# Start of the projection phase: order of the first piece's matmuls on TensorE and the place of one weight split on ScalarE

A Trainium2 kernel in raw Bass, reviewed for correctness before it was run.

## The reference

~~~python
import jax, jax.numpy as jnp
from jax import lax
import numpy as np
D_MODEL = 1024
BATCH = 1
SEQ = 256
DEPTH = 1
DEC_BATCH = 8
DEC_SEQ = 8
PAST_LEN = 2048
PAGE_SIZE = 128
LRU_WIDTH = D_MODEL
LRU_HEADS = 16
LRU_BLOCK = LRU_WIDTH // LRU_HEADS
LRU_C = 8.0
CONV_A_WIDTH = 4
SC_WIDTH = D_MODEL
CONV_B_WIDTH = 3
IN_WIDTH = 2 * LRU_WIDTH + 3 * SC_WIDTH + 2 * D_MODEL
N_EXPERTS = 32
TOP_K = 4
D_FF = D_MODEL
SWIGLU_LIMIT = 7.0
SWIGLU_ALPHA = 1.702
MOE_BLOCK = 128
LN_EPS = 1e-5
DEEPNORM_ALPHA = (2.0 * DEPTH) ** 0.25
DEEPNORM_BETA = (8.0 * DEPTH) ** -0.25
kernel_name = "hawk_shortconv_moe_deepnorm_step"
def layernorm(x, g, b):
    xf = x.astype(jnp.float32)
    mu = jnp.mean(xf, axis=-1, keepdims=True)
    var = jnp.mean(jnp.square(xf - mu), axis=-1, keepdims=True)
    y = (xf - mu) * lax.rsqrt(var + LN_EPS) * g.astype(jnp.float32) + b.astype(jnp.float32)
    return y.astype(x.dtype)
def causal_dwconv(x, buf, w):
    width = w.shape[0]
    s = x.shape[1]
    xp = jnp.concatenate([buf.astype(x.dtype), x], axis=1)
    y = xp[:, 0:s] * w[0]
    for k in range(1, width):
        y = y + xp[:, k:k + s] * w[k]
    return y, xp[:, -(width - 1):]
def rglru(x, wa, ba, wx, bx, lam, h0):
    bsz, s, _ = x.shape
    xb = x.reshape(bsz, s, LRU_HEADS, LRU_BLOCK)
    r = jax.nn.sigmoid((jnp.einsum("bshi,hij->bshj", xb, wa).reshape(bsz, s, LRU_WIDTH) + ba).astype(jnp.float32))
    i = jax.nn.sigmoid((jnp.einsum("bshi,hij->bshj", xb, wx).reshape(bsz, s, LRU_WIDTH) + bx).astype(jnp.float32))
    log_a = -LRU_C * r * jax.nn.softplus(-lam.astype(jnp.float32))
    a = jnp.exp(log_a)
    b = jnp.sqrt(-jnp.expm1(2.0 * log_a)) * (i * x.astype(jnp.float32))
    b = b.at[:, 0].add(a[:, 0] * h0.astype(jnp.float32))
    def combine(left, right):
        a_l, b_l = left
        a_r, b_r = right
        return a_l * a_r, a_r * b_l + b_r
    _, h = lax.associative_scan(combine, (a, b), axis=1)
    return h.astype(x.dtype), h[:, -1].astype(x.dtype)
def moe_ffn(x, router_w, router_b, w_gu, b_gu, w_down, b_down):
    bsz, s, d = x.shape
    t = bsz * s
    x2 = x.reshape(t, d)
    logits = x2.astype(jnp.float32) @ router_w.astype(jnp.float32) + router_b.astype(jnp.float32)
    top_vals, top_idx = lax.top_k(logits, TOP_K)
    gates = jax.nn.softmax(top_vals, axis=-1).astype(x.dtype)
    n_assign = t * TOP_K
    flat_e = top_idx.reshape(n_assign).astype(jnp.int32)
    flat_tok = jnp.repeat(jnp.arange(t, dtype=jnp.int32), TOP_K)
    flat_w = gates.reshape(n_assign)
    order = jnp.argsort(flat_e)
    sorted_e = flat_e[order]
    counts = jnp.zeros((N_EXPERTS,), jnp.int32).at[flat_e].add(1)
    padded = (counts + MOE_BLOCK - 1) // MOE_BLOCK * MOE_BLOCK
    start = jnp.cumsum(counts) - counts
    end_pad = jnp.cumsum(padded)
    start_pad = end_pad - padded
    dest = start_pad[sorted_e] + jnp.arange(n_assign, dtype=jnp.int32) - start[sorted_e]
    n_blocks = -(-n_assign // MOE_BLOCK) + N_EXPERTS
    n_rows = n_blocks * MOE_BLOCK
    row_tok = jnp.full((n_rows,), t, jnp.int32).at[dest].set(flat_tok[order])
    row_w = jnp.zeros((n_rows,), x.dtype).at[dest].set(flat_w[order])
    block_e = jnp.minimum(
        jnp.searchsorted(end_pad, jnp.arange(n_blocks, dtype=jnp.int32) * MOE_BLOCK, side="right"),
        N_EXPERTS - 1)
    x_rows = jnp.concatenate([x2, jnp.zeros((1, d), x.dtype)], axis=0)[row_tok]
    x_rows = x_rows.reshape(n_blocks, MOE_BLOCK, d)
    def expert_block(args):
        xb, e = args
        gu = xb @ w_gu[e] + b_gu[e]
        gate = jnp.minimum(gu[:, :D_FF], SWIGLU_LIMIT)
        up = jnp.clip(gu[:, D_FF:], -SWIGLU_LIMIT, SWIGLU_LIMIT)
        h = (up + 1.0) * (gate * jax.nn.sigmoid(SWIGLU_ALPHA * gate))
        return h @ w_down[e] + b_down[e]
    y_rows = lax.map(expert_block, (x_rows, block_e)).reshape(n_rows, d)
    y = jax.ops.segment_sum(y_rows * row_w[:, None], row_tok, num_segments=t + 1)[:t]
    return y.reshape(bsz, s, d)
def hybrid_layer(x, h0, conv_a_buf, sc_buf, w_in, b_in, conv_a_w, conv_a_b, lru_wa, lru_ba, lru_wx, lru_bx,
                 lru_lambda, conv_b_w, w_out, ln1_g, ln1_b, router_w, router_b, w_gu, b_gu, w_down, b_down,
                 ln2_g, ln2_b):
    proj = x @ w_in + b_in
    splits = [LRU_WIDTH, 2 * LRU_WIDTH, 2 * LRU_WIDTH + SC_WIDTH, 2 * LRU_WIDTH + 2 * SC_WIDTH,
              2 * LRU_WIDTH + 3 * SC_WIDTH, 2 * LRU_WIDTH + 3 * SC_WIDTH + D_MODEL]
    xa, ga, b_gate, c_gate, v_sc, m_a, m_b = jnp.split(proj, splits, axis=-1)
    xa_c, conv_a_new = causal_dwconv(xa, conv_a_buf, conv_a_w)
    h, h_last = rglru(xa_c + conv_a_b, lru_wa, lru_ba, lru_wx, lru_bx, lru_lambda, h0)
    y_a = h * jax.nn.gelu(ga)
    u_c, sc_new = causal_dwconv(c_gate * v_sc, sc_buf, conv_b_w)
    y_b = b_gate * u_c
    mixed = (jax.nn.sigmoid(m_a) * y_a + jax.nn.sigmoid(m_b) * y_b) @ w_out
    x = layernorm(DEEPNORM_ALPHA * x + mixed, ln1_g, ln1_b)
    x = layernorm(DEEPNORM_ALPHA * x + moe_ffn(x, router_w, router_b, w_gu, b_gu, w_down, b_down), ln2_g, ln2_b)
    return x, h_last, conv_a_new, sc_new
def setup_inputs(seed: int = 0) -> dict:
    key = jax.random.key(seed)
    ks = jax.random.split(key, 26)
    nrm = lambda k, shape, scale: scale * jax.random.normal(k, shape, jnp.float32)
    u = jax.random.uniform(ks[9], (DEPTH, LRU_WIDTH), jnp.float32, 0.9, 0.999)
    a0 = u ** (1.0 / LRU_C)
    lru_lambda = jnp.log(a0) - jnp.log1p(-a0)
    return {
        "x_prompt": nrm(ks[0], (BATCH, SEQ, D_MODEL), 1.0),
        "x_sample": nrm(ks[1], (DEC_BATCH, DEC_SEQ, D_MODEL), 1.0),
        "state_rglru_h": nrm(ks[2], (DEPTH, DEC_BATCH, LRU_WIDTH), 0.5),
        "state_rglru_conv": nrm(ks[3], (DEPTH, DEC_BATCH, CONV_A_WIDTH - 1, LRU_WIDTH), 1.0),
        "state_shortconv": nrm(ks[4], (DEPTH, DEC_BATCH, CONV_B_WIDTH - 1, SC_WIDTH), 1.0),
        "w_in": nrm(ks[5], (DEPTH, D_MODEL, IN_WIDTH), D_MODEL ** -0.5),
        "b_in": nrm(ks[6], (DEPTH, IN_WIDTH), 0.02),
        "conv_a_w": nrm(ks[7], (DEPTH, CONV_A_WIDTH, LRU_WIDTH), CONV_A_WIDTH ** -0.5),
        "conv_a_b": nrm(ks[8], (DEPTH, LRU_WIDTH), 0.02),
        "lru_wa": nrm(ks[10], (DEPTH, LRU_HEADS, LRU_BLOCK, LRU_BLOCK), LRU_BLOCK ** -0.5),
        "lru_ba": nrm(ks[11], (DEPTH, LRU_WIDTH), 0.02),
        "lru_wx": nrm(ks[12], (DEPTH, LRU_HEADS, LRU_BLOCK, LRU_BLOCK), LRU_BLOCK ** -0.5),
        "lru_bx": nrm(ks[13], (DEPTH, LRU_WIDTH), 0.02),
        "lru_lambda": lru_lambda,
        "conv_b_w": nrm(ks[14], (DEPTH, CONV_B_WIDTH, SC_WIDTH), CONV_B_WIDTH ** -0.5),
        "w_out": nrm(ks[15], (DEPTH, D_MODEL, D_MODEL), DEEPNORM_BETA * D_MODEL ** -0.5),
        "ln1_g": 1.0 + nrm(ks[16], (DEPTH, D_MODEL), 0.02),
        "ln1_b": nrm(ks[17], (DEPTH, D_MODEL), 0.02),
        "router_w": nrm(ks[18], (DEPTH, D_MODEL, N_EXPERTS), D_MODEL ** -0.5),
        "router_b": nrm(ks[19], (DEPTH, N_EXPERTS), 0.01),
        "w_gu": nrm(ks[20], (DEPTH, N_EXPERTS, D_MODEL, 2 * D_FF), D_MODEL ** -0.5),
        "b_gu": nrm(ks[21], (DEPTH, N_EXPERTS, 2 * D_FF), 0.02),
        "w_down": nrm(ks[22], (DEPTH, N_EXPERTS, D_FF, D_MODEL), DEEPNORM_BETA * D_FF ** -0.5),
        "b_down": nrm(ks[23], (DEPTH, N_EXPERTS, D_MODEL), 0.02),
        "ln2_g": 1.0 + nrm(ks[24], (DEPTH, D_MODEL), 0.02),
        "ln2_b": nrm(ks[25], (DEPTH, D_MODEL), 0.02),
    }
def reference(x_prompt, x_sample, state_rglru_h, state_rglru_conv, state_shortconv, w_in, b_in, conv_a_w,
              conv_a_b, lru_wa, lru_ba, lru_wx, lru_bx, lru_lambda, conv_b_w, w_out, ln1_g, ln1_b, router_w,
              router_b, w_gu, b_gu, w_down, b_down, ln2_g, ln2_b):
    xp, xs = x_prompt, x_sample
    bp = x_prompt.shape[0]
    hp_l, cp_l, sp_l, hs_l, cs_l, ss_l = [], [], [], [], [], []
    for l in range(DEPTH):
        params = (w_in[l], b_in[l], conv_a_w[l], conv_a_b[l], lru_wa[l], lru_ba[l], lru_wx[l], lru_bx[l],
                  lru_lambda[l], conv_b_w[l], w_out[l], ln1_g[l], ln1_b[l], router_w[l], router_b[l],
                  w_gu[l], b_gu[l], w_down[l], b_down[l], ln2_g[l], ln2_b[l])
        h0 = jnp.zeros((bp, LRU_WIDTH), xp.dtype)
        ca0 = jnp.zeros((bp, CONV_A_WIDTH - 1, LRU_WIDTH), xp.dtype)
        cb0 = jnp.zeros((bp, CONV_B_WIDTH - 1, SC_WIDTH), xp.dtype)
        xp, hp, cp, sp = hybrid_layer(xp, h0, ca0, cb0, *params)
        xs, hs, cs, ss = hybrid_layer(xs, state_rglru_h[l], state_rglru_conv[l], state_shortconv[l], *params)
        hp_l.append(hp); cp_l.append(cp); sp_l.append(sp)
        hs_l.append(hs); cs_l.append(cs); ss_l.append(ss)
    return (xp, xs, jnp.stack(hp_l), jnp.stack(cp_l), jnp.stack(sp_l), jnp.stack(hs_l), jnp.stack(cs_l),
            jnp.stack(ss_l))
_drawn_inputs = setup_inputs
def setup_inputs(seed=0):
    import zlib
    import numpy as np
    out = dict(_drawn_inputs(seed))
    spreads = {}
    factors = {'lru_ba': 8.0,
     'lru_bx': 7.129,
     'router_b': 3.084,
     'b_gu': 8.0,
     'b_down': 6.379,
     'ln2_g': 2.85,
     'ln2_b': 2.807}
    for name, (base, spread) in spreads.items():
        noise = np.random.default_rng([zlib.crc32(name.encode()), seed]).standard_normal(out[name].shape)
        drawn = base * np.exp(spread * noise) if base else spread * noise
        out[name] = __import__('jax').numpy.asarray(drawn.astype(out[name].dtype))
    for name, factor in factors.items():
        out[name] = (out[name] * factor).astype(out[name].dtype)
    return out
~~~

## The kernel before

This version passed the check below.

Parts that the change does not touch are left out, as marked.

~~~python
from contextlib import ExitStack
import concourse.bass as bass
from concourse import mybir
P = 128
D = 1024
KC = D // P
SEQ, DB, DS = 256, 8, 8
NS = DB * DS
T = SEQ + NS
TILES = [(0, P), (P, P), (2 * P, NS)]
IN_W = 7 * D
NP = 7 * KC
RING = 4
SLOTS, UNITS = 11, 6
HALVED = (0, 1, 2, 4, 10)
SLOT_OF = (2, 0, 1, 4, 3, 5, 6, 7, 8, 9, 10)
FREED, SPLIT = SLOTS, SLOTS + 4
WIDE = 4 * D
LOOP = 14
ALONE = (0, LOOP, LOOP + 2)
AHEAD, FIRST_X = 3, 3
NE, TOPK, FF = 32, 4, 1024
ROWS = 64
MAX_EXTRA = T * TOPK // ROWS
NB = (T + ROWS - 1) // ROWS
HALF = 512
ALPHA = 2.0 ** 0.25
EPS = 1e-5
LIMIT, SW_ALPHA = 7.0, 1.702
XA, GA, BG, CG, V, MA, MB = range(7)
ORDER = [XA, CG, V, GA, BG, MA, MB]
CAW, CAB, LBA, LBX, LAM, CBW, BIN = 0, 32, 40, 48, 56, 64, 88
NPRM = BIN + 7 * KC
ALU = mybir.AluOpType
ACT = mybir.ActivationFunctionType
AX_X = mybir.AxisListType.X
# ... lines 37 to 41 left out
XB, TB, CB = 2, 3, (4, 6, 4)
NEXT_LAST = ((1, 6), (0, 4), (2, 2))
LAST_SUMS = ((1, 6), (0, 4), (2, 0))
T_ORDER = (2, 0, 1)
XT_BANK = {2: 5, 0: 0, 1: 2}
LG_BANK = {2: 4, 0: 5, 1: 0}
PREV, LIST = LOOP - 1, 24
LOWEST, HIGHEST = -3.0e38, 3.0e38
# ... lines 50 to 56 left out
def hybrid_layer(nc, x_prompt, x_sample, state_h, state_conv, state_sc, w_in, b_in, conv_a_w,
# ... lines 58 to 62 left out
    with ctx:
        def sb(name, shape, dt=F32):
            return ctx.enter_context(nc.sbuf_tensor(name, shape, dt))
        def sem(name):
            return ctx.enter_context(nc.semaphore(name))
        base = -(-nc.sbuf_base // 32) * 32
        size = (nc.sbuf_usable_end - base) // 32 * 32
        ctx.enter_context(nc.sbuf_tensor("arena", [P, size // 4], F32))
        slot = 4 * WIDE
        XT, X1 = SLOTS * slot, SLOTS * slot + 12 * D
        MID = X1 + 12 * D
        MID_SIZE = 10 * D
# ... lines 75 to 84 left out
        ring = place("ring", [P, 2 * SLOTS, WIDE // 2], 0)
        raw = place("raw", [P, RING, KC, P], 8 * slot)
        w_hi = place("w_hi", [P, RING, KC, P], 9 * slot, F32R)
        w_lo = place("w_lo", [P, RING, KC, P], 4 * slot, F32R)
        dsm = place("dsm", [P, 2 * D], 7 * slot + 8 * D)
        bias_raw = place("bias_raw", [P, 3 * HALF], 2 * slot)[:, :]
# ... lines 91 to 108 left out
        st_rows = x1[:, 2, :]
        x_hi = place("x_hi", [P, KC, T], 6 * slot, F32R)
        x_lo = place("x_lo", [P, KC, T], 6 * slot + 10 * D, F32R)
        ln_b = place("ln_b", [P, D], 7 * slot)[:, :]
        ln_g = place("ln_g", [P, D], 7 * slot + 4 * D)[:, :]
# ... lines 114 to 140 left out
        PS = ctx.enter_context(nc.psum_tensor("PS", [P, 8, HALF], F32))
# ... lines 142 to 187 left out
        prm_in, st_in, wab_in, misc_in, ln_in = (sem(n) for n in
                                                 ("prm_in", "st_in", "wab_in", "misc_in", "ln_in"))
        raw_in = [sem(f"raw_in{j}") for j in range(RING)]
        hi_ok, lo_ok = sem("hi_ok"), sem("lo_ok")
        wout_in = [sem(f"wout_in{j}") for j in range(4)]
        bias_in, bias_hi, bias_ok = sem("bias_in"), sem("bias_hi"), sem("bias_ok")
# ... lines 194 to 198 left out
        x_turned, prm_turned, st_turned = sem("x_turned"), sem("prm_turned"), sem("st_turned")
        proj_done, proj_taken = sem("proj_done"), sem("proj_taken")
        gates_done, gates_taken = sem("gates_done"), sem("gates_taken")
        wcur_ok = sem("wcur_ok")
        prm_ok = sem("prm_ok")
        xa_free, cv_free, xc_ok, block_ok = sem("xa_free"), sem("cv_free"), sem("xc_ok"), sem("block_ok")
        t_ok, sq_ok = sem("t_ok"), sem("sq_ok")
        xlo_ok = sem("xlo_ok")
        wout_done, shifted = sem("wout_done"), sem("shifted")
        mixhi_ok, mixlo_ok, outhi_ok, outlo_ok = (sem(n) for n in ("mixhi_ok", "mixlo_ok", "outhi_ok", "outlo_ok"))
# ... lines 209 to 233 left out
        HALF_K = KC // 2
# ... lines 235 to 238 left out
        def half_of(n, h):
            if n == 0:
                return ring[:, 5 + h, :]
            if n == 4 and h == 0:
                return x_tok[:, 0:2, :].rearrange("p a n -> p (a n)")
            return ring[:, 2 * SLOT_OF[n % SLOTS] + h, :]
# ... lines 245 to 252 left out
        def placed(n):
# ... lines 254 to 256 left out
            n -= UNITS * (NE - 2)
            return (NE - 2 + n // 4, n % 4) if n < 8 else (NE - 2 + (n - 8) // 2, 4 + n % 2)
        def landed(n, it):
            twice = 2 if (n - UNITS * LOOP) % SLOTS < 2 * UNITS - SLOTS else 1
            return it * (16 * twice) + 16 * (n // SLOTS + 1 + (n % SLOTS in HALVED))
        def rows_in(i):
            return i + 1 if i < LOOP + 2 else i + 2
        @block.sync
        def _(sp):
            def load_piece(q):
                if q >= RING:
                    sp.wait_ge(lo_ok, q - RING + 1)
                col = ORDER[q % 7] * D + (q // 7) * P
                sp.dma_start(raw[:, q % RING], win_v[:, :, col:col + P]).then_inc(raw_in[q % RING], 16)
            def rows_of_unit(n, e):
                first, u = placed(n)
                e = ds(first if e is None else e, 1)
                if u < 4:
                    return 2, w_gu[0, e, 2 * u * P:2 * (u + 1) * P, :].rearrange("a (p j) n -> p (a j) n", j=2)
# ... lines 276 to 291 left out
            for src, n in ((conv_a_w, 32), (conv_a_b, 8), (lru_ba, 8), (lru_bx, 8), (lru_lambda, 8), (conv_b_w, 24)):
                v = src[0] if n > 8 else src
                sp.dma_start(vrows[rows:rows + n, 0, :], v.rearrange("a (c p) -> (a c) p", p=P)).then_inc(prm_in, 16)
                rows += n
# ... lines 296 to 301 left out
            sp.wait_ge(zero_ok, 1)
            for a, w in enumerate((lru_wa, lru_wx)):
                for j in range(2):
                    sp.dma_start(wab[64 * j:64 * j + 64, a, :, 64 * j:64 * j + 64],
# ... lines 306 to 315 left out
            def load_out(j):
                sp.dma_start(out_rows(j), wout_v[:, 2 * j:2 * j + 2, :]).then_inc(wout_in[j], 16)
            for q in range(7, NP):
                load_piece(q)
                if q % 4 == 3 and 7 <= q < 7 + 4 * (KC + 2):
                    k = (q - 7) // 4
                    if k == 6:
# ... lines 323 to 325 left out
                    elif k < KC:
                        load_out(k - 6)
                    else:
                        load_half(10, k - KC).then_inc(unit_in[10], 16)
            sp.dma_start(rw[:, :, :], router_w[0].rearrange("(k p) e -> p k e", p=P)).then_inc(misc_in, 16)
            sp.dma_start(rb[:, 0:NE], router_b[0:1, :].to_broadcast([P, NE])).then_inc(misc_in, 16)
            sp.dma_start(ln_g, ln1_g[0:1, :].to_broadcast([P, D])).then_inc(ln_in, 16)
            for j in range(2, 4):
                sp.wait_ge(lo_ok, NP - 6 + 2 * j)
                load_out(j)
            sp.wait_ge(proj_done, NP)
            sp.dma_start(ln_b, ln1_b[0:1, :].to_broadcast([P, D])).then_inc(ln_in, 16)
            load_unit(6)
# ... lines 339 to 352 left out
            for n in range(SLOTS, UNITS * (LOOP + 2)):
# ... lines 354 to 357 left out
                elif n == SPLIT:
                    load_half(n, 1).then_inc(unit_in[4], 16)
                else:
                    load_unit(n)
            sp.wait_ge(items_ok, 1)
            n_loop = sp.value_load(pairs[0:1, 0:1], min_val=1, max_val=1 + MAX_EXTRA // 2)
            n_more = sp.value_load(pairs[0:1, 1:2], min_val=0, max_val=MAX_EXTRA // 2)
            with sp.If(n_loop > 1):
                with sp.Fori(1, n_loop) as it:
                    for s in range(2):
                        e = sp.value_load(items[0:1, 0, ds(2 * it + (s + 1), 1)], min_val=0, max_val=NE - 1)
                        for u in range(UNITS):
                            j = UNITS * s + u
                            before = (j - SLOTS if j >= SLOTS else
                                      j - 2 * UNITS if j >= 2 * UNITS - SLOTS else j + SLOTS - 2 * UNITS)
                            sp.wait_ge(used, it * (2 * UNITS) + (UNITS * LOOP + before + 1))
                            load_unit(UNITS * LOOP + j, e)
# ... lines 375 to 383 left out
            sp.dma_start(ln2b, ln2_b[0:1, :].to_broadcast([P, D])).then_inc(ln2_in, 16)
            for q, (t, _) in enumerate(LAST_SUMS):
                t0, n = TILES[t]
                sp.wait_ge(out_ok, q + 1)
                dst = y_prompt[0, t0:t0 + n, :] if t < 2 else y_sample.rearrange("b s d -> (b s) d")
                sp.dma_start(dst, x1[0:n, t, :]).then_inc(out_sem, 16)
            sp.wait_ge(out_sem, 48)
        @block.gpsimd
        def _(pool):
            pool.memset(ident[:, :], 0.0).then_inc(pool_own, 1)
            pool.memset(upper[:, :], 1.0).then_inc(pool_own, 1)
            pool.memset(ones[:, :], 1.0).then_inc(const_ok, 1)
            pool.wait_ge(pool_own, 2)
            pool.affine_select(out=ident[:, :], in_=ident[:, :], compare_op=ALU.not_equal, fill=1.0,
                               base=0, pattern=[[-1, P]], channel_multiplier=1).then_inc(const_ok, 1)
            pool.affine_select(out=upper[:, :], in_=upper[:, :], compare_op=ALU.is_gt, fill=0.0,
                               base=0, pattern=[[1, P]], channel_multiplier=-1).then_inc(const_ok, 1)
            pool.memset(wab, 0.0).then_inc(zero_ok, 1)
            pool.memset(rb[:, NE:], 0.0).then_inc(pad_ok, 1)
            pool.iota(iota, pattern=[[1, ROWS]], base=1, channel_multiplier=0,
                      allow_small_or_imprecise_dtypes=True).then_inc(const_ok, 1)
            pool.iota(row_no[:, :], pattern=[[0, 1]], base=0, channel_multiplier=1,
                      allow_small_or_imprecise_dtypes=True).then_inc(const_ok, 1)
        @block.scalar
        def _(act):
            def split_high(q):
                act.wait_ge(raw_in[q % RING], 16 * (q // RING + 1))
                if q >= RING:
                    act.wait_ge(proj_done, q - RING + 1)
                act.activation(w_hi[:, q % RING], raw[:, q % RING], ACT.Copy).then_inc(hi_ok, 1)
            act.dma_start(x_tok[0:NS, 2, :], x_sample.rearrange("b s d -> (b s) d")).then_inc(x_in[2], 16)
            for k in range(KC):
                if k == FIRST_X:
                    split_high(0)
                act.wait_ge(x_turned, k + 1)
                act.activation(x_hi[:, k, :], PS[:, k, 0:T], ACT.Copy).then_inc(proj_taken, 1)
            for q in range(1, AHEAD):
                split_high(q)
            act.wait_ge(prm_turned, 1)
            act.activation(prm, PS[:, 6, 0:NPRM], ACT.Copy).then_inc(gates_taken, 1)
            act.wait_ge(st_turned, 1)
            act.activation(stT, PS[:, 7, 0:KC * 48].rearrange("p (k r) -> p k r", k=KC), ACT.Copy)\
               .then_inc(gates_taken, 1)
            split_high(AHEAD)
            act.wait_ge(prm_ok, 1)
            act.activation(spt[:, 0, :], spt[:, 1, :], ACT.Exp, scale=-1.0).then_inc(prm_ok, 1)
            for q in range(NP):
                c, j = q // 7, q % 7
                m = ORDER[j]
                bias = prm[:, BIN + m * KC + c:BIN + m * KC + c + 1]
                if 0 < q < NP - AHEAD:
                    split_high(q + AHEAD)
                if q == 5:
                    act.wait_ge(prm_ok, 3)
                if q == 8:
                    act.wait_ge(bias_in, 128)
                    act.activation(bias4[:, :, :].rearrange("p b n -> p (b n)"), bias_raw, ACT.Copy)\
                       .then_inc(bias_hi, 1)
                act.wait_ge(proj_done, q + 1)
                ps = PS[:, j % 6, 0:T]
                if m == XA:
                    act.wait_ge(xa_free, c + 1)
                    act.activation(xa_p[:, 3:259], pr(ps), ACT.Identity, bias=bias)
                    act.activation(xa_s[:, :, 3:11], sm(ps), ACT.Identity, bias=bias).then_inc(proj_taken, 1)
                elif m in (CG, V, BG):
                    if m == CG:
                        act.wait_ge(block_ok, c + 1)
                    act.activation({CG: cgt, V: vt, BG: bgt}[m], ps, ACT.Identity, bias=bias).then_inc(proj_taken, 1)
                elif m == GA:
                    act.activation(gel, ps, ACT.Gelu_apprx_tanh, bias=bias).then_inc(proj_taken, 1)
                else:
                    dst, o = (tma, c) if m == MA else (tmb, KC + c)
                    act.activation(dst, ps, ACT.Tanh, bias=bhalf[:, o:o + 1], scale=0.5).then_inc(proj_taken, 1)
                if j == 6:
                    act.wait_ge(gates_done, 2 * c + 2)
                    act.activation(ti, PS[:, 7, 0:T], ACT.Tanh, bias=ghalf[:, KC + c:KC + c + 1], scale=0.5)\
                       .then_inc(gates_taken, 1)
                    act.activation(tr, PS[:, 6, 0:T], ACT.Tanh, bias=ghalf[:, c:c + 1], scale=0.5)\
                       .then_inc(gates_taken, 1)
                    act.wait_ge(gates_taken, 2 * c + 4)
                    act.activation(tr, tr, ACT.Tanh, bias=sp2[:, c:c + 1], scale=sp2[:, c:c + 1]).then_inc(t_ok, 1)
                    act.wait_ge(t_ok, c + 1)
                    act.activation(sq, tr, ACT.Sqrt).then_inc(sq_ok, 1)
            def turned(q):
                t0, n = TILES[T_ORDER[q]]
                act.wait_ge(x1_turned, q + 1)
                b = XT_BANK[T_ORDER[q]]
                if n == P:
                    src = PS[:, b:b + 2, :].rearrange("p a (k m) -> p (a k) m", m=P)
                else:
                    src = PS[:, b, :].rearrange("p (k m) -> p k m", m=n)
                act.activation(xT[:, :, t0:t0 + n], src, ACT.Copy).then_inc(x1T_ok, 1)
            act.wait_ge(wcur_ok, KC)
            act.wait_ge(block_ok, HALF_K + 1)
            for t in range(2):
                act.activation(mix_s[:, t, 0], mix_of(t), ACT.Copy).then_inc(mixhi_ok, 1)
            act.wait_ge(proj_done, NP)
            for k in range(HALF_K):
                act.wait_ge(wout_in[k // 2], 16)
                act.activation(out_hi[:, k, :], out_rows(k // 2)[:, k % 2, :], ACT.Copy).then_inc(outhi_ok, 1)
            act.wait_ge(wout_done, 1)
            act.activation(x1[0:NS, 2, HALF:D], PS[64:64 + NS, 4, :], ACT.Copy).then_inc(shifted, 1)
            for q, t in enumerate(T_ORDER):
                n = TILES[t][1]
                act.wait_ge(var_ok, q + 1)
                act.activation(mv[0:n, t, 3:4], mv[0:n, t, 2:3], ACT.Sqrt).then_inc(std_ok, 1)
                if q == 1:
                    turned(0)
            turned(1)
            t0, n = TILES[T_ORDER[2]]
            for h in range(2):
                act.wait_ge(x1_turned, 3 + h)
                act.activation(xT[:, 4 * h:4 * h + 4, t0:t0 + n],
                               PS[:, XT_BANK[T_ORDER[2]] + h, :].rearrange("p (k m) -> p k m", m=n), ACT.Copy)\
                   .then_inc(x1T_ok, 1)
            act.wait_ge(so_turned, 1)
            act.activation(so_rows.rearrange("r (a n) -> r a n", a=2), PS[0:54, 6:8, :], ACT.Copy)\
               .then_inc(so_ok, 1)
            act.wait_ge(top_ok, 3)
            act.activation(ek, ek, ACT.Exp).then_inc(exp_ok, 1)
            def take_xg(count):
                act.wait_ge(xg_done, count)
                act.activation(xg_sb, PS[:, XB, :], ACT.Copy).then_inc(xg_ok, 1)
            def take_xgT(count):
                act.wait_ge(tx_done, count)
                act.activation(xgT_f, PS[:, TB, :], ACT.Copy).then_inc(xgT_ok, 1)
            take_xg(1)
            take_xgT(1)
            act.wait_ge(pos_turned, 1)
# ... lines 513 to 555 left out
            for missing, bank in ((2, XB), (0, 1)):
                act.wait_ge(used, 2 * UNITS * n_more + (UNITS * NE - missing))
                for a in range(2):
                    act.activation(y_rows(a, 0), PS[64 * a:64 * a + 64, bank, :], ACT.Copy).then_inc(yhi_ok, 1)
            for q, (t, _) in enumerate(LAST_SUMS):
                n = TILES[t][1]
                act.wait_ge(sum_ok, q + 1)
                act.activation(mean[0:n, t:t + 1], total[0:n, t:t + 1], ACT.Copy, scale=-1.0 / D).then_inc(mean_ok, 1)
                act.wait_ge(mean_ok, q + 1)
                act.activation(squares[0:n, :], y_acc[0:n, t, :], ACT.Square, bias=mean[0:n, t:t + 1],
                               accum_out=square[0:n, t:t + 1]).then_inc(square_ok, 1)
            act.wait_ge(spread2_ok, 1)
            act.activation(root, spread, ACT.Sqrt).then_inc(root_ok, 1)
            act.wait_ge(so_out, 96)
        @block.tensor
        def _(pe):
            mm = pe.matmul
            def keep_warm(n, bank):
                for _ in range(n):
                    mm(PS[:, bank, :], ones_r[:, :], bias4[:, 0, :], start=True, stop=True)
            def keep_busy(n, bank):
                for _ in range(n):
                    mm(PS[:, bank, 0:P], ones[:, :], ones[:, :], start=True, stop=True)
            pe.wait_ge(const_ok, 1)
            keep_busy(12, 7)
            pe.wait_ge(const_ok, 5)
            def turn_tokens(t, k):
                t0, n = TILES[t]
                return pe.transpose(PS[:, k, t0:t0 + n], x_tok[0:n, t, k * P:(k + 1) * P], ident[0:n, 0:n])
            pe.wait_ge(x_in[0], 16)
            for k in range(KC):
                turn_tokens(0, k)
            pe.wait_ge(x_in[2], 16)
            pe.wait_ge(x_in[1], 16)
            for k in range(KC):
                turn_tokens(2, k)
                turn_tokens(1, k).then_inc(x_turned, 1)
            def turn_rows():
                pe.wait_ge(prm_in, 112)
                pe.transpose(PS[:, 6, 0:BIN], vrows[0:BIN, 0, :], ident[0:BIN, 0:BIN])
                pe.transpose(PS[:, 6, BIN:NPRM], vrows[0:7 * KC, 1, :], ident[0:7 * KC, 0:7 * KC])\
                  .then_inc(prm_turned, 1)
                pe.wait_ge(st_in, 48)
                for k in range(KC):
                    last = pe.transpose(PS[:, 7, k * 48:(k + 1) * 48], st_rows[0:48, k * P:(k + 1) * P],
                                        ident[0:48, 0:48])
                last.then_inc(st_turned, 1)
            for q in range(NP):
                c, j = q // 7, q % 7
                pe.wait_ge(lo_ok, q + 1)
                if q > 0:
                    pe.wait_ge(proj_taken, 7 * c + {0: 8, 6: 9}.get(j, j + 2))
                for k in range(KC):
                    if q == 0:
                        pe.wait_ge(xlo_ok, k + 1)
                    for n, (w, x) in enumerate(((w_hi, x_hi), (w_hi, x_lo), (w_lo, x_hi))):
                        last = mm(PS[:, j % 6, 0:T], w[:, q % RING, k, :], x[:, k, :],
                                  start=(k == 0 and n == 0), stop=(k == KC - 1 and n == 2))
                last.then_inc(proj_done, 1)
                if q == 0:
                    turn_rows()
                if j == 6:
                    pe.wait_ge(wcur_ok, c + 1)
                    pe.wait_ge(xc_ok, c + 1)
                    pe.wait_ge(gates_taken, 2 * c + 2)
                    for a in range(2):
                        mm(PS[:, 6 + a, 0:T], wcur[:, a, :], xc, start=True, stop=True).then_inc(gates_done, 1)
            pe.wait_ge(proj_taken, KC + 7 * KC)
            def project(t, a, ks):
                t0, n = TILES[t]
                out = PS[64 * a:64 * a + n, 4, :] if t == 2 else PS[0:n, 2 * t + a, :]
                first, final = {2: (0, KC - 1), 0: (HALF_K, -1), 1: (-1, KC - 1)}[t]
                for k in ks:
                    last = mm(out, mixT[:, k, t0:t0 + n], out_rows(k // 2)[:, k % 2, a * HALF:(a + 1) * HALF],
                              start=(k == first), stop=(k == final))
                return last
            def project_split(t, a):
                cols = slice(a * HALF, (a + 1) * HALF)
                for k in range(HALF_K):
                    pe.wait_ge(outlo_ok, k + 1)
                    for n, (x, w) in enumerate(((0, out_hi[:, k, :]), (1, out_hi[:, k, :]), (0, out_lo(k)))):
                        last = mm(PS[:, 2 * t + a, :], mix_s[:, t, x, k, :], w[:, cols],
                                  start=(t == 1 and k == 0 and n == 0), stop=(t == 0 and k == HALF_K - 1 and n == 2))
                return last
            for k in range(KC - 1):
                pe.wait_ge(block_ok, k + 2)
                pe.wait_ge(wout_in[k // 2], 16)
                for a in range(2):
                    last = project(2, a, [k])
                if k == HALF_K - 1:
                    last.then_inc(first_read, 1)
            project(0, 0, range(HALF_K, KC - 1))
            pe.wait_ge(block_ok, KC + 1)
            for a in range(2):
                last = project(2, a, [KC - 1])
            last.then_inc(wout_done, 1)
            project(0, 0, [KC - 1])
            project(0, 1, range(HALF_K, KC))
            pe.wait_ge(mixlo_ok, 1)
            for a in range(2):
                project_split(0, a).then_inc(wout_done, 1)
            pe.wait_ge(mixlo_ok, 2)
            for a in range(2):
# ... lines 659 to 662 left out
            def turn_x1(q, half=None):
                n = TILES[T_ORDER[q]][1]
                pe.wait_ge(x1_ok, q + 1 + (half or 0))
                for k in range(KC) if half is None else range(4 * half, 4 * half + 4):
                    b = XT_BANK[T_ORDER[q]] + (k * n) // HALF
                    o = (k * n) % HALF
                    last = pe.transpose(PS[:, b, o:o + n], x1[0:n, T_ORDER[q], k * P:(k + 1) * P], ident[0:n, 0:n])
                last.then_inc(x1_turned, 1)
            def logits(q):
                t = T_ORDER[q]
                t0, n = TILES[t]
                out = PS[0:n, LG_BANK[t], t * NE:(t + 2) * NE]
                mm(out, ones[0:1, 0:n], rb[0:1, :], start=True, stop=False)
                pe.wait_ge(x1T_ok, q + 1)
                for k in range(KC):
                    if q == 2 and k == KC // 2:
                        pe.wait_ge(x1T_ok, q + 2)
                    blocks = min(2, KC - k)
                    last = mm(out[:, 0:blocks * NE], xT[:, k, t0:t0 + n],
                              rw[:, k:k + blocks, :].rearrange("p a e -> p (a e)"), start=False, stop=(k == KC - 1))
                return last
# ... lines 684 to 699 left out
            pe.wait_ge(mask_ok, 1)
            mm(PS[:, 5, 0:3 * NE], upper_r[:, :], mask[:, :, :].rearrange("p t e -> p (t e)"), start=True, stop=False)
            mm(PS[:, 5, NE:3 * NE], ones_r[:, :], mask[:, 0:2, :].rearrange("p t e -> p (t e)"),
               start=False, stop=False)
            mm(PS[:, 5, 2 * NE:3 * NE], ones_r[:, :], mask[:, 0, :], start=False, stop=True).then_inc(rank_done, 1)
            for t in range(3):
                last = mm(PS[:, 4, 3 * NE:4 * NE], ones_r[:, :], mask[:, t, :], start=(t == 0), stop=(t == 2))
            last.then_inc(cnt_done, 1)
            keep_warm(3, 1)
            pe.wait_ge(so_ok, 1)
            def gather(count):
                pe.wait_ge(oh_ok, count)
                for t, (t0, n) in enumerate(TILES):
                    for a in range(2):
                        last = mm(PS[64 * a:64 * a + 64, XB, :], onehot[0:n, t, :],
                                  x1[0:n, t, a * HALF:(a + 1) * HALF], start=(t == 0), stop=(t == 2))
                last.then_inc(xg_done, 1)
# ... lines 717 to 726 left out
            def combine(t, par, bank):
                t0, n = TILES[t]
                for a in range(2):
                    last = mm(PS[0:n, bank + a, :], onehotT[:, par, t0:t0 + n], ys[:, a, :], start=True, stop=True)
                last.then_inc(c_done, 1)
            gather(1)
            def turn_tables():
                pe.wait_ge(pos_ok, 1)
                for t, (t0, n) in enumerate(TILES):
                    last = pe.transpose(PS[:, 6, t0:t0 + n], pos4[0:n, t], ident[0:n, 0:n])
                last.then_inc(pos_turned, 1)
                pe.wait_ge(tab_ok, 1)
                for a in range(2):
                    last = mm(PS[0:1, 5, 128 + a * NE:128 + (a + 1) * NE], tabc[:, a:a + 1], ident[:, 0:NE],
                              start=True, stop=True)
                last.then_inc(tab_done, 1)
# ... lines 743 to 751 left out
            def add_bias(par):
                for b in range(2):
                    mm(PS[:, b, :], chosen(par), bias4[:, b, :], start=True, stop=False)
            def add_down_bias(par, bank):
                mm(PS[:, bank, :], chosen(par), bias4[:, 2, :], start=True, stop=False)
            def one_expert(i, it):
                s, n = i % 2, UNITS * i
# ... lines 759 to 767 left out
                for u in range(4):
                    if i == 0 and u == 2:
                        turn_tables()
                    w = unit(n + u, it)
                    for j in range(2):
                        for b in range(2):
                            for a in range(2):
                                last = mm(PS[64 * a:64 * a + 64, b, :], xgT[:, 2 * (u % 2) + j, u // 2, :],
                                          w[2 * j + b][:, a * HALF:(a + 1) * HALF],
                                          start=False, stop=(u == 3 and j == 1))
                    last.then_inc(used, 1)
                if i == 0:
                    pe.wait_ge(posT_ok, 1)
                mm(PS[:, TB, 0:T], chosen(s), posT4[:, :], start=True, stop=True).then_inc(spread_done, 1)
                if i > 0:
                    pe.wait_ge(ylo_ok, 2 * it + i)
# ... lines 784 to 805 left out
                for u in range(2):
                    w = unit(n + 4 + u, it)
                    for j in range(4):
                        for a in range(2):
                            last = mm(PS[64 * a:64 * a + 64, XB, :], hT[:, j, u, :],
                                      w[j][:, a * HALF:(a + 1) * HALF],
                                      start=False, stop=(u == 1 and j == 3))
                    last.then_inc(used, 1)
            for i in range(LOOP):
# ... lines 815 to 827 left out
            def gate_up(n):
                for u in range(4):
                    w = unit(n + u, n_more)
                    for j in range(2):
                        for b in range(2):
                            for a in range(2):
                                last = mm(PS[64 * a:64 * a + 64, b, :], xgT[:, 2 * (u % 2) + j, u // 2, :],
                                          w[2 * j + b][:, a * HALF:(a + 1) * HALF],
                                          start=False, stop=(u == 3 and j == 1))
                    last.then_inc(used, 1)
            def spread(s):
                mm(PS[:, TB, 0:T], chosen(s), posT4[:, :], start=True, stop=True).then_inc(spread_done, 1)
            def down(w, h, u, rows, bank):
                for j in rows:
                    for a in range(2):
                        last = mm(PS[64 * a:64 * a + 64, bank, :], h[:, j, u, :],
                                  w[j][:, a * HALF:(a + 1) * HALF], start=False, stop=(u == 1 and j == 3))
                return last
            i, n, twice = NE - 1, UNITS * (NE - 2), 2 * n_more
# ... lines 847 to 875 left out
            for u in range(2):
                w = rows_at(n + 10 + u)
                for half in range(2):
                    pe.wait_ge(last_in[2 * u + half], 16)
                    last = down(w, hT_last, u, (2 * half, 2 * half + 1), 1)
                    if u == 0 and half == 1:
                        pe.wait_ge(ylo_ok, twice + i)
                        pe.wait_ge(c_taken, 6 * n_more + 3 * i)
                        for t, bank in NEXT_LAST:
                            combine(t, 0, bank)
                last.then_inc(used, 1)
            for q, (t, bank) in enumerate(LAST_SUMS):
                pe.wait_ge(c_taken, 6 * n_more + (3 * i + q + 1))
            for a in range(2):
                pe.wait_ge(ylo_ok, 2 * n_more + (NE + a))
                for t, bank in LAST_SUMS:
                    t0, n = TILES[t]
                    last = mm(PS[0:n, bank + a, :], onehotT[:, 1, t0:t0 + n], ys[:, a, :], start=True, stop=True)
                    if a == 1:
                        last.then_inc(c_done, 1)
        @block.vector
        def _(dve):
# ... lines 898 to 900 left out
            def split_low(q):
                dve.wait_ge(hi_ok, q + 1)
                dve.tensor_tensor(w_lo[:, q % RING], raw[:, q % RING], w_hi[:, q % RING].bitcast(F32),
                                  ALU.subtract).then_inc(lo_ok, 1)
            dve.wait_ge(const_ok, 3)
            dve.tensor_copy(upper_r[:, :], upper[:, :])
            dve.tensor_copy(ones_r[:, :], ones[:, :]).then_inc(consts_r, 1)
            for k in range(KC):
                if k == FIRST_X:
                    split_low(0)
                dve.wait_ge(proj_taken, k + 1)
                dve.tensor_tensor(x_lo[:, k, :], PS[:, k, 0:T], x_hi[:, k, :].bitcast(F32), ALU.subtract)\
                   .then_inc(xlo_ok, 1)
            for q in range(1, AHEAD):
                split_low(q)
            dve.wait_ge(gates_taken, 1)
# ... lines 917 to 922 left out
            link(dve.tensor_scalar(sp2, q, 0.0, None, ALU.max))
            split_low(AHEAD)
            dve.wait_ge(prm_ok, 2)
            link(dve.tensor_scalar(s1, ez, 2.0, None, ALU.add))
# ... lines 927 to 948 left out
            for c in range(KC):
                def ahead(j):
                    if 7 * c + j < NP:
                        split_low(7 * c + j)
                def taken(j):
                    dve.wait_ge(proj_taken, c * 7 + (KC + j))
                def state(lo, n):
                    return stT[:, ds(c, 1), lo:lo + n].rearrange("p a r -> p (a r)")
# ... lines 957 to 1020 left out
            def normalise(t, n, src, count, g, b):
                link(dve.bn_aggr(mv[0:n, t, 0:2], stat[0:n, t, :, :]))
                dve.tensor_scalar(mv[0:n, t, 2:3], mv[0:n, t, 1:2], (4 if count < 3 else 1) * EPS, None, ALU.add)\
                   .then_inc(var_ok, 1)
                dve.wait_ge(var_ok, count + 1)
# ... lines 1026 to 1061 left out
            dve.wait_ge(ln_in, 32)
            for q, t in enumerate(T_ORDER):
                n = TILES[t][1]
                if q == 2:
                    constants()
                for h in range(2):
                    dve.wait_ge(wout_done, {2: 1, 0: 3, 1: 4 + h}[t])
                    cols = slice(h * HALF, (h + 1) * HALF)
                    if t == 2 and h == 1:
                        dve.wait_ge(shifted, 1)
                        mixed = x1[0:n, t, cols]
                    else:
                        mixed = PS[0:n, 2 * t + h, :]
                    link(stt(x1[0:n, t, cols], x_tok[0:n, t, cols], 2 * ALPHA, mixed, ALU.mult, ALU.add))
                    statistics(t, n, halves(x1[0:n, t, :]), h)
                normalise(t, n, halves(x1[0:n, t, :]), q, ln_g, ln_b).then_inc(x1_ok, 1)
            dve.wait_ge(x1_ok, 4)
            for q, t in enumerate(T_ORDER):
                n = TILES[t][1]
                dve.wait_ge(lg_done, q + 1)
# ... lines 1082 to 1098 left out
            def pick(par, e, b=None):
                for t in range(3):
                    if b is None:
                        last = dve.tensor_scalar(onehot[:, t, :], iota, posm[:, t, e:e + 1], None, ALU.is_equal)
                    else:
                        last = dve.tensor_scalar(onehot[:, t, :], iota, shift[:, ds(b, 1)], posm[:, t, ds(e, 1)],
                                                 ALU.add, ALU.is_equal)
# ... lines 1106 to 1158 left out
            def one_expert(i, it, before, row, following):
                s = i % 2
                if i > 0 and i != LOOP + 2:
                    low_part(2 * it + i)
                if i + 1 < NE:
# ... lines 1164 to 1173 left out
                if i == 0:
                    dve.wait_ge(gate_ok, 1)
                    dve.wait_ge(items_ok, 1)
                    dve.wait_ge(used, 5)
                for q, t in enumerate((2, 1, 0)):
                    count = 6 * it + (3 * i + q + 1)
                    last = begin(t) if i == 0 else add(t, before, count, CB[t])
                    last.then_inc(c_taken, 1)
            for i in range(LOOP):
# ... lines 1183 to 1199 left out
            for i in range(LOOP + 2, NE - 2):
                one_expert(i, n_more, e_last if i == LOOP + 2 else i - 1, row_at[:, 0:1], (i + 1,))
            def activate(s, units, count, h):
                dve.wait_ge(used, 2 * UNITS * n_more + units)
# ... lines 1204 to 1249 left out
_INS = ["x_prompt", "x_sample", "state_rglru_h", "state_rglru_conv", "state_shortconv", "w_in", "b_in", "conv_a_w",
        "conv_a_b", "lru_wa", "lru_ba", "lru_wx", "lru_bx", "lru_lambda", "conv_b_w", "w_out", "ln1_g", "ln1_b",
        "router_w", "router_b", "w_gu", "b_gu", "w_down", "b_down", "ln2_g", "ln2_b"]
_OUTS = [(1, SEQ, D), (DB, DS, D), (1, 1, D), (1, 1, 3, D), (1, 1, 2, D), (1, DB, D), (1, DB, 3, D), (1, DB, 2, D)]
def kernel(**inputs):
# ... lines 1255 to 1260 left out
    for name in _INS:
        a = _np.ascontiguousarray(inputs[name])
        arrays[f"in_{name}"] = a
        args.append(nc.dram_tensor(f"in_{name}", a.shape, _mybir.dt.from_np(a.dtype), kind="ExternalInput").ap())
    for i, shape in enumerate(_OUTS):
        args.append(nc.dram_tensor(f"out_{i}", shape, _mybir.dt.float32, kind="ExternalOutput").ap())
# ... lines 1267 to 1270 left out
~~~

## The change

The change aims to start the first projection sooner. TensorE no longer waits for the low half of the first weight piece before its first matmul. It runs all high-by-high products as each `x_hi` block lands, then the `x_lo` products, and only then the `w_lo` products. On ScalarE, the split of piece 9 moves behind the first block's gate activations, so that those do not queue behind a weight piece that arrives late.

~~~diff
--- before.py
+++ after.py
@@ -430,9 +430,9 @@
             for q in range(NP):
                 c, j = q // 7, q % 7
                 m = ORDER[j]
                 bias = prm[:, BIN + m * KC + c:BIN + m * KC + c + 1]
-                if 0 < q < NP - AHEAD:
+                if 0 < q < NP - AHEAD and q != 6:
                     split_high(q + AHEAD)
                 if q == 5:
                     act.wait_ge(prm_ok, 3)
                 if q == 8:
@@ -463,8 +463,10 @@
                     act.wait_ge(gates_taken, 2 * c + 4)
                     act.activation(tr, tr, ACT.Tanh, bias=sp2[:, c:c + 1], scale=sp2[:, c:c + 1]).then_inc(t_ok, 1)
                     act.wait_ge(t_ok, c + 1)
                     act.activation(sq, tr, ACT.Sqrt).then_inc(sq_ok, 1)
+                if q == 6:
+                    split_high(q + AHEAD)
             def turned(q):
                 t0, n = TILES[T_ORDER[q]]
                 act.wait_ge(x1_turned, q + 1)
                 b = XT_BANK[T_ORDER[q]]
@@ -601,17 +603,27 @@
                                         ident[0:48, 0:48])
                 last.then_inc(st_turned, 1)
             for q in range(NP):
                 c, j = q // 7, q % 7
-                pe.wait_ge(lo_ok, q + 1)
+                pe.wait_ge(hi_ok if q == 0 else lo_ok, q + 1)
                 if q > 0:
                     pe.wait_ge(proj_taken, 7 * c + {0: 8, 6: 9}.get(j, j + 2))
-                for k in range(KC):
-                    if q == 0:
-                        pe.wait_ge(xlo_ok, k + 1)
-                    for n, (w, x) in enumerate(((w_hi, x_hi), (w_hi, x_lo), (w_lo, x_hi))):
-                        last = mm(PS[:, j % 6, 0:T], w[:, q % RING, k, :], x[:, k, :],
-                                  start=(k == 0 and n == 0), stop=(k == KC - 1 and n == 2))
+                parts = (w_hi, x_hi), (w_hi, x_lo), (w_lo, x_hi)
+                if q == 0:
+                    pe.wait_ge(xlo_ok, 1)
+                    for n, (w, x) in enumerate(parts):
+                        if n == 2:
+                            pe.wait_ge(lo_ok, 1)
+                        for k in range(KC):
+                            if n < 2:
+                                pe.wait_ge((proj_taken, xlo_ok)[n], k + 1)
+                            last = mm(PS[:, 0, 0:T], w[:, 0, k, :], x[:, k, :], start=(k == 0 and n == 0),
+                                      stop=(k == KC - 1 and n == 2))
+                else:
+                    for k in range(KC):
+                        for n, (w, x) in enumerate(parts):
+                            last = mm(PS[:, j % 6, 0:T], w[:, q % RING, k, :], x[:, k, :],
+                                      start=(k == 0 and n == 0), stop=(k == KC - 1 and n == 2))
                 last.then_inc(proj_done, 1)
                 if q == 0:
                     turn_rows()
                 if j == 6:
~~~

## The check

The check is the build for the chip, then a run in the instruction-level simulator with its race detector on. The run must end, and the outputs must be finite and agree with the reference within bounds. The ways it can end:

A. it passes
B. a data race: two accesses to the same memory (SBUF, PSUM or DRAM) that nothing orders, a PSUM bank conflict among them
C. a semaphore race: a wait that different increments can meet, or an increment or clear that is not ordered with a wait and can change what the wait sees
D. deadlock or hang: instructions wait on each other for ever, whether the build finds the cycle, the simulator stops, or the run times out
E. NaN or inf turns up in an output or on the way
F. wrong values: finite, but they differ from the reference by more than the check allows
G. a read of memory that was never written or still holds another tile's data, or an access out of bounds
H. the build refuses the kernel: no space, an operand or instruction that the hardware rules do not allow, or a check of the builder such as low-precision accumulation
I. the chip stops the program with an error

## The review, before the run

**PSUM bank 0 at q = 0.** The tokens for k = 0 sit in `PS[:, 0, 0:T]`. ScalarE reads them for `x_hi` and VectorE reads them for `x_lo`. The first matmul has `start=True` and overwrites that bank.

The new code keeps `pe.wait_ge(xlo_ok, 1)` before any matmul. VectorE's first subtraction itself waited for `proj_taken` 1, so both readers of bank 0 are finished. While the group runs, the other engines read only later banks, so there is no bank conflict.

**Accumulation group.** There are 24 matmuls into one region. `start` is set only at k = 0, n = 0, which is issued first. `stop` is set only at k = 7, n = 2, which is issued last. Nothing else writes bank 0 in between. The set of products is unchanged and only the fp32 order differs, for one of 56 pieces.

**Operands at q = 0.**
- `w_hi[:, 0]` is covered by `hi_ok` ≥ 1, which only ScalarE's `split_high` increments.
- `x_hi[:, k]` is covered by `proj_taken` ≥ k + 1. Its first eight increments are exactly the eight `x_hi` copies, in order, from one engine.
- `x_lo[:, k]` is covered by `xlo_ok` ≥ k + 1.
- `w_lo[:, 0]` is covered by `pe.wait_ge(lo_ok, 1)` at n = 2, before its first read.

None of these increments needs the first projection. ScalarE's `x_hi` loop needs `x_turned` and `raw_in[0]`. VectorE needs `proj_taken` and `hi_ok`. There is no cycle here.

**What follows q = 0.** `turn_rows` writes banks 6 and 7. The n = 1 pass has waited for `xlo_ok` 8, so both readers of those banks are done. For q = 1 to 5 the wait on `proj_taken` is weak (3 to 7), but `xlo_ok` 8 already frees every bank. For q > 0 the loop is the old one, with the same `lo_ok` and `proj_taken` waits.

**The moved split.** Before the change, pieces 4 to 55 were split at q = 1 to 52. Now q = 6 is skipped at the top and done at the bottom. Piece 9 is therefore still split once, after piece 8 and before piece 10, and `hi_ok` keeps its meaning as a count.

`split_high(9)` still waits for `raw_in[1]` ≥ 48 and `proj_done` ≥ 6, so `w_hi[1]` is free of piece 5. VectorE's `split_low(9)` waits for `hi_ok` 10, which also covers `w_lo[1]`. SP reloads `raw[1]` with piece 13 only after `lo_ok` 10. A consumer of `hi_ok` 10 now learns more than before, never less. No visible consumer of `t_ok`, `sq_ok` or `gates_taken` needs the split to have run earlier.

**Least trusted place: a cycle through VectorE.** ScalarE now performs split 9 only after `act.wait_ge(gates_done, 2)`. TensorE gives that after `lo_ok` 7, `wcur_ok` 1, `xc_ok` 1 and `gates_taken` 2.
- `lo_ok` 7 needs splits 0 to 6, all before this point.
- `gates_taken` 2 comes from the `prm` and `stT` copies, also earlier.
- The danger is VectorE reaching `ahead(9)` at c = 0 before it posts `wcur_ok` 1 or `xc_ok` 1, since it would then wait for `hi_ok` 10 for ever.

That loop body is left out. `xc` needs only the XA piece (j = 0), while piece 9 could be split only after `proj_done` 6. Splits 4 to 8 are enough to fill the time before it. The old order already placed split 10 behind the gates, so `ahead(10)` must come after `xc_ok`. `ahead(9)` is one step earlier and very probably comes after it too.

If `ahead(9)` precedes VectorE's wait for `t_ok` or `sq_ok`, that is only a delay. After `gates_done`, ScalarE needs nothing from VectorE before split 9. The waits on `xa_free` 2 and `block_ok` 2 come later in its program.

**SP.** Piece 9 is loaded after `lo_ok` 6, and the gate weights are requested before the load loop. SP therefore adds no cycle.

**Build.** Shapes, dtypes and instruction kinds are the same.

Chances: A 0.87, B 0.03, C 0.01, D 0.06, E 0.005, F 0.015, G 0.005, H 0.005, I 0.0.

Forecast: A

## The result

The version passed the check.

## An earlier try

An earlier version of this change failed with a data race:

~~~text
PsumBankConflict: PSUM bank conflict (core 0): PE WRITE(PS) and the earlier DVE READ(PS) both use PSUM bank 0, partitions 0-31, and nothing orders them: the earlier instruction is DVE instruction #5 and engine PE is only synchronized with DVE instructions through #0. Two engines may not access one 2048-byte PSUM bank within the same 32-partition quadrant at the same time, reads included and whether or not their bytes overlap (here partitions 0-127 on DVE and 0-127 on PE): the bank is one single-ported RAM per partition and the hardware does not arbitrate. On trn2 the NEFF runs to completion and NRT reports TRAINIUM_NC_ERROR_TYPE_PSUM_COLLISION (NRT_EXEC_COMPLETED_WITH_ERR, code 1004), a colliding read can return corrupted data and a colliding Activation or DVE write is mostly dropped; measured for every pairing of a PE write, an Activation read or write and a DVE read or write in one block, clean across quadrants and across banks. Order the two with a semaphore wait, or put them on different banks. (neuron-cc's scheduler fences such pairs, in a pass concourse does not run; Tile serializes the accesses to each PSUM bank.)
[cut]
~~~

From that version to this one:

~~~diff
--- before.py
+++ after.py
@@ -603,18 +603,19 @@
                                         ident[0:48, 0:48])
                 last.then_inc(st_turned, 1)
             for q in range(NP):
                 c, j = q // 7, q % 7
                 pe.wait_ge(hi_ok if q == 0 else lo_ok, q + 1)
                 if q > 0:
                     pe.wait_ge(proj_taken, 7 * c + {0: 8, 6: 9}.get(j, j + 2))
                 parts = (w_hi, x_hi), (w_hi, x_lo), (w_lo, x_hi)
                 if q == 0:
+                    pe.wait_ge(xlo_ok, 1)
                     for n, (w, x) in enumerate(parts):
                         if n == 2:
                             pe.wait_ge(lo_ok, 1)
                         for k in range(KC):
                             if n < 2:
                                 pe.wait_ge((proj_taken, xlo_ok)[n], k + 1)
                             last = mm(PS[:, 0, 0:T], w[:, 0, k, :], x[:, k, :], start=(k == 0 and n == 0),
                                       stop=(k == KC - 1 and n == 2))
                 else:
~~~

## Which parts matter

Each of these was run through the same check:

- the change without its part at lines 434 to 434 (from `if 0 < q < NP - AHEAD:`) of the kernel before: failed with a data race ("RaceCondition: Single-core race (core 0) / READ(raw_50) without proper synchronization with prior op WRITE(raw_50) that updates raw_in1 to 64, but this READ only waited on raw_in1 >= 48. The prior op is SDMA packets on HWDGE queue of SP (qSPDynamicHW) engines 0,1,2,3,4,5,6,7,8,9,10,11,12,13,14,15 (#39 on engine 0). / Prior Instruction I-148 :  SP DMACopy wait:S[lo_ok]>=10 out=[dt.float32@raw_50_set+1024:[[4096, 128], [128, 8], [1, 128]]] in=[dt.float32@in_w_in_set+6272:[[7168, 128], [917504, 8], [1, 128]]] queue=qSPDynamicHW mode=Copy oob_is_err=True cce")
- the change without its part at lines 467 to 467 (from `def turned(q):`) of the kernel before: deadlocked ("DeadlockException: Deadlock detected! / simulate(): machine quiescent with 15 timeline(s) still parked — deadlock: /   core 0 I-1384: parked on SemWait { wait: SyncWait { sync_type: semaphore, id: 145, ant_name: Some("proj_done"), wait_mode: sem_ge_imm, wait_value: Some(56), wait_reg: None }, receive_overhead_ns: 8 }")
- the change without its part at lines 605 to 613 (from `pe.wait_ge(lo_ok, q + 1)`) of the kernel before: passed the check

## Why

**Bank 0 at the first piece.** `PS[:, 0, 0:T]` holds the turned tokens for k = 0. ScalarE reads it into `x_hi`, VectorE reads it for `x_lo`, and TensorE then overwrites it with `start=True`.

The high-by-high pass waits on `proj_taken`, which covers only ScalarE's read. VectorE's read is covered by `pe.wait_ge(xlo_ok, 1)` ahead of the first matmul. The earlier try differed only in lacking that line. It failed with a `PsumBankConflict` between a PE write and an earlier DVE read, "both use PSUM bank 0, partitions 0-31, and nothing orders them". The kernel before had the same protection through `pe.wait_ge(xlo_ok, k + 1)` at k = 0, and also through its wait for `lo_ok` 1, since VectorE's `split_low(0)` comes after its subtraction for k = 0; moving the `x_lo` products and their wait to a later pass, together with waiting for `hi_ok` in place of `lo_ok` at q = 0, took that protection from in front of the first matmul.

**Operands and the group.** `hi_ok` 1 covers `w_hi[:, 0]`, and `proj_taken` k + 1 covers each `x_hi` block. `xlo_ok` k + 1 covers each `x_lo` block, and `lo_ok` 1 covers `w_lo[:, 0]`. The 24 matmuls have one `start`, issued first, and one `stop`, issued last. Dropping the `lo_ok` wait at n = 2 was not run. In VectorE's code `split_low(0)` comes before the subtraction for k = 3, so `xlo_ok` 8 comes later in that queue anyway.

**Banks reused after piece 0.** `turn_rows` writes banks 6 and 7. The second pass reaches `xlo_ok` 8, so VectorE has read all eight banks by then. Each of VectorE's reads had waited for ScalarE's copy of the same block.

**Piece 9 must be split exactly once.** `hi_ok` is a count, so the skip at the top and the call at the bottom belong together.

- Without the skip, piece 9 is split twice. The top call takes `hi_ok` to 10, VectorE can take `lo_ok` to 10, and SP then loads piece 13 (13 − 4 + 1 = 10) into `raw[1]`. The second `split_high(9)` still reads `raw[1]` after waiting only for 48. That is the race reported: the write "updates raw_in1 to 64, but this READ only waited on raw_in1 >= 48".
- Without the call at the bottom, there are 55 splits. `split_low(55)` waits for `hi_ok` 56, so `lo_ok` 56 and `proj_done` 56 never come. The run stopped with a waiter on `proj_done` 56.

**No cycle from the later place.** In ScalarE's code `act.wait_ge(gates_done, 2)` now stands before `split_high(9)`. The gate matmuls on TensorE stand after `wcur_ok` 1 and `xc_ok` 1. VectorE would close a cycle if it waited for `hi_ok` 10 before posting those two. Its loop body is left out, but the pass rules this out. So does the run with the old TensorE wait and loop (lines 605 to 613), which kept the moved split and passed.

**Not settled.** That last run shows the ScalarE move stands without the TensorE reorder. The reorder without the move was not run as a whole; the two runs above each removed only half of the move. No run shows a gain in time or the size of the rounding change from the new order of the sums.

## On a chip

The order on bank 0 rests on semaphores in the code, so it does not depend on the simulator's timing; the Trainium skill's page "PSUM — Partial Sum Buffer" says that two engines on one bank and quadrant at the same time raise `PSUM_COLLISION` with status 1004, and that colliding reads return wrong data. Whether the first projection starts sooner on a chip, and how the chip rounds the reordered sums, rests on nothing shown.

## The review in hindsight

The forecast was right. The deciding step was to list both readers of bank 0 and to find the wait for the second: "VectorE's first subtraction itself waited for `proj_taken` 1, so both readers of bank 0 are finished." The earlier try, which lacked exactly that wait, failed at that place.

The count of splits was also right. "Piece 9 is therefore still split once, after piece 8 and before piece 10" is the property that both half-removed variants break, one with a race and one with a deadlock.

The place named as least trusted, a cycle through VectorE, proved sound. The argument from the old order was good: `split_high(10)` already stood behind the gates, so VectorE's `ahead(10)` had to come after `xc_ok`. The last step to `ahead(9)` was marked as probable, which was fair with that body left out.

## What to carry to other kernels

When a loop of matmuls is reordered, list what each removed or moved wait protected besides its operand. A wait for an operand's completion may also be the only thing that keeps a PSUM bank from being overwritten while another engine reads it. When one step of a counted pipeline moves to another place, check that it still runs exactly once: a second run let a buffer be refilled under a reader here, and a missing one left the last wait one short.
